# A change to a kernel

A Trainium2 kernel in Tile. Each change is traced through the code before it is run; then its result is given, and at the end why.

## The inputs

From the reference program:

~~~python
D_MODEL = 1024
BATCH = 1
SEQ = 2048
DEPTH = 1
GLA_WIDTH = D_MODEL // 2
DIFF_WIDTH = D_MODEL - GLA_WIDTH
GLA_HEADS = 4
GLA_DV = GLA_WIDTH // GLA_HEADS
GLA_DK = GLA_DV // 2
GLA_QK = GLA_HEADS * GLA_DK
GLA_GATE_RANK = 16
GLA_GATE_NORM = 16.0
GLA_CHUNK = 64
DIFF_HEADS = 4
DIFF_DV = DIFF_WIDTH // DIFF_HEADS
DIFF_DQK = DIFF_DV // 2
DIFF_QK = DIFF_HEADS * 2 * DIFF_DQK
Q_BLOCK = 128
ROPE_THETA = 10000.0
D_FF = 4 * D_MODEL
EPS = 1e-6
N_ADA = 6
PROJ_SIZES = (GLA_QK, GLA_QK, GLA_WIDTH, GLA_GATE_RANK, GLA_WIDTH, DIFF_QK, DIFF_QK, DIFF_WIDTH)
PROJ_WIDTH = sum(PROJ_SIZES)
kernel_name = "hybrid_gla_diffattn_parallel_block"
_drawn_inputs = setup_inputs
def setup_inputs(seed: int = 0) -> dict:
    key = jax.random.key(seed)
    ks = jax.random.split(key, 24)
    f32 = jnp.float32
    def nrm(k, shape, scale):
        return jax.random.normal(k, shape, f32) * scale
    def gain(k, shape):
        return 1.0 + 0.02 * jax.random.normal(k, shape, f32)
    offsets = jax.random.randint(ks[2], (BATCH, 1), 0, 1024, dtype=jnp.int32)
    positions = offsets + jnp.arange(SEQ, dtype=jnp.int32)[None, :]
    return {
        "x": nrm(ks[0], (BATCH, SEQ, D_MODEL), 1.0),
        "c": nrm(ks[1], (BATCH, D_MODEL), 1.0),
        "positions": positions,
        "ada_w": nrm(ks[3], (DEPTH, D_MODEL, N_ADA * D_MODEL), D_MODEL ** -0.5),
        "ada_b": nrm(ks[4], (DEPTH, N_ADA * D_MODEL), 0.02),
        "pre_norm_mix": gain(ks[5], (DEPTH, D_MODEL)),
        "post_norm_mix": gain(ks[6], (DEPTH, D_MODEL)),
        "w_in": nrm(ks[7], (DEPTH, D_MODEL, PROJ_WIDTH), D_MODEL ** -0.5),
        "gla_gate_w": nrm(ks[8], (DEPTH, GLA_GATE_RANK, GLA_QK), GLA_GATE_RANK ** -0.5),
        "gla_gate_b": nrm(ks[9], (DEPTH, GLA_QK), 0.1),
        "gla_norm": gain(ks[10], (DEPTH, GLA_DV)),
        "lambda_q1": nrm(ks[11], (DEPTH, DIFF_DQK), 0.1),
        "lambda_k1": nrm(ks[12], (DEPTH, DIFF_DQK), 0.1),
        "lambda_q2": nrm(ks[13], (DEPTH, DIFF_DQK), 0.1),
        "lambda_k2": nrm(ks[14], (DEPTH, DIFF_DQK), 0.1),
        "diff_norm": gain(ks[15], (DEPTH, DIFF_DV)),
        "w_out": nrm(ks[16], (DEPTH, D_MODEL, D_MODEL), D_MODEL ** -0.5),
        "pre_norm_mlp": gain(ks[17], (DEPTH, D_MODEL)),
        "post_norm_mlp": gain(ks[18], (DEPTH, D_MODEL)),
        "w_up": nrm(ks[19], (DEPTH, D_MODEL, D_FF), D_MODEL ** -0.5),
        "w_down": nrm(ks[20], (DEPTH, D_FF, D_MODEL), D_FF ** -0.5),
    }
def setup_inputs(seed=0):
    import zlib
    import numpy as np
    out = dict(_drawn_inputs(seed))
    spreads = {}
    factors = {'pre_norm_mix': 3.6,
     'post_norm_mix': 4.775,
     'gla_norm': 6.727,
     'lambda_k1': 4.77,
     'lambda_q2': 5.39,
     'lambda_k2': 7.916,
     'diff_norm': 8.0,
     'pre_norm_mlp': 5.91,
     'post_norm_mlp': 6.343}
    for name, (base, spread) in spreads.items():
        noise = np.random.default_rng([zlib.crc32(name.encode()), seed]).standard_normal(out[name].shape)
        drawn = base * np.exp(spread * noise) if base else spread * noise
        out[name] = __import__('jax').numpy.asarray(drawn.astype(out[name].dtype))
    for name, factor in factors.items():
        out[name] = (out[name] * factor).astype(out[name].dtype)
    return out
~~~

## The kernel

This version passes the check below. Parts that the changes do not touch are left out, as marked.

~~~python
import math
from contextlib import ExitStack
import concourse.bass as bass
import concourse.tile as tile
from concourse import mybir
from concourse.masks import make_identity
from concourse._compat import with_exitstack
F32 = mybir.dt.float32
F32R = mybir.dt.float32r
BF16 = mybir.dt.bfloat16
I32 = mybir.dt.int32
AF = mybir.ActivationFunctionType
ALU = mybir.AluOpType
AX = mybir.AxisListType
PSUM = bass.MemoryType.PSUM
DRAM = bass.MemoryType.DRAM
P = 128
S = 2048
D = 1024
NK = D // P
NH = 4
DFF = 4096
EPS = 1e-6
NT = S // 512
NTOK = S // P
LAM_INIT = 0.8 - 0.6 * math.exp(-0.3 * 0)
GNORM = 16.0
NEG = -3.0e38
HALVES = (64, 32, 16, 8, 4, 2, 1)
MIN_DECAY = 1.0e-17
# ... lines 31 to 33 left out
WL = 2
RA = 2.0
RB = 2.0
RC = 1.5
# ... lines 38 to 41 left out
MAGIC = 12582912.0
PI_LO = 3.1415925
# ... lines 44 to 47 left out
):
    nc = tc.nc
    dram = ctx.enter_context(tc.tile_pool(name="dram", bufs=1, space=DRAM))
    const = ctx.enter_context(tc.tile_pool(name="const", bufs=1))
    kS = [dram.tile([4, P, S], F32, name=f"kS{h}") for h in range(2)]
    qS = [dram.tile([4, P, S], F32, name=f"qS{h}") for h in range(2)]
    vS = [dram.tile([P, NTOK, 2, P], F32, name=f"vS{q}") for q in range(2)]
    ropeS = [dram.tile([2, P, 512], F32, name=f"ropeS{t}") for t in range(NT)]
    gvS = [dram.tile([P, 4, 512], F32, name=f"gvS{t}") for t in range(NT)]
    sogS = [dram.tile([P, NH, 512], F32, name=f"sogS{t}") for t in range(NT)]
    mixS = [dram.tile([P, 4, 2 * NH, 2, P], F32, name=f"mixS{t}") for t in range(NT)]
    gtS = [dram.tile([1, D], F32, name=f"gtS{i}") for i in range(2)]
    xnS = [dram.tile([P, 8, NK, P], F32, name=f"xnS{g}") for g in range(2)]
    x1S = [dram.tile([P, D], F32, name=f"x1S{i}") for i in range(NTOK)]
    ident = const.tile([P, P], F32, name="ident")
    make_identity(nc, ident)
    ones = const.tile([P, P], F32, name="ones")
    nc.vector.memset(ones, 1.0)
    tri = const.tile([P, P], F32, name="tri")
# ... lines 67 to 69 left out
    cst = const.tile([P, 4], F32, name="cst")
# ... lines 71 to 75 left out
    ccol = const.tile([P, NK], F32, name="ccol")
    nc.sync.dma_start(ccol, c)
    cols = const.tile([P, 48], F32, name="cols")
    prem = const.tile([P, 2, NK], F32, name="prem")
    postm = const.tile([P, 2, NK], F32, name="postm")
    gnc = const.tile([P, 2], F32, name="gnc")
    gbc = const.tile([P, 2], F32, name="gbc")
    ivf = const.tile([P, 1], F32, name="ivf")
    gw2 = const.tile([32, 2, P], F32, name="gw2")
    lamt = const.tile([P, 4, 64], F32, name="lamt")
# ... lines 86 to 98 left out
    neglam = const.tile([P, 1], F32, name="neglam")
    ebt = const.tile([P, NT, 2, 4], F32, name="ebt")
    def rsqrt_col(pool, ss, n, inv_n, tag):
        y = pool.tile([P, n], F32, tag=tag + "y", name=tag + "y", bufs=2)
        nc.scalar.activation(y, ss, AF.Ln, scale=inv_n, bias=eps_c)
        nc.scalar.activation(y, y, AF.Exp, scale=-0.5)
        v = pool.tile([P, n], F32, tag=tag + "v", name=tag + "v", bufs=2)
        nc.vector.tensor_scalar(v, ss, inv_n, EPS, op0=ALU.mult, op1=ALU.add)
        w = pool.tile([P, n], F32, tag=tag + "w", name=tag + "w", bufs=2)
        nc.vector.tensor_tensor(w, y, y, op=ALU.mult)
        nc.vector.scalar_tensor_tensor(w, w, -0.5, v, op0=ALU.mult, op1=ALU.mult)
        r = pool.tile([P, n], F32, tag=tag + "r", name=tag + "r", bufs=2)
        nc.vector.scalar_tensor_tensor(r, w, 1.5, y, op0=ALU.add, op1=ALU.mult)
        return r
    def load_norm(src, xp, slots, on_act=False):
        xts = []
        ss = xp.tile([P, 4], F32, tag="nss", name="nss", bufs=2)
        for i in range(4):
            xt = xp.tile([P, D], F32, tag=slots[i][0], name="nx", bufs=slots[i][1])
            nc.sync.dma_start(xt, src[i])
            junk = xp.tile([P, D], BF16, tag="njunk", name="njunk", bufs=1)
# ... lines 120 to 128 left out
    def modulate(xts, a1, sh, hi, lo, tp, ttag, tb, pp, ptags):
        for k in range(NK):
            ps = pp.tile([P, 512], F32, tag=ptags[k % len(ptags)], name="ntr",
                         bufs=4 if ptags[k % len(ptags)] == "C" else 2)
            for i in range(4):
                nc.tensor.transpose(ps[:, i * P:(i + 1) * P], xts[i][:, k * P:(k + 1) * P], ident)
            hf = tp.tile([P, 512], F32, tag=ttag, name="nhf", bufs=tb)
            nc.scalar.activation(hf, ps, AF.Identity, bias=sh[:, k:k + 1], scale=a1[:, k:k + 1])
            nc.vector.tensor_copy(hi[:, k, :], hf)
            eng = nc.gpsimd if k % 2 else nc.vector
            eng.tensor_tensor(lo[:, k, :], hf, hi[:, k, :].bitcast(F32), op=ALU.subtract)
    finished = set()
    def attention(tlist, sb, pw, pb, pp, tags, kb_, vb_, lag):
        steps = [(t, h, j) for t in tlist for h in range(NH) for j in range(4)]
        heads, qts, tiles, outs, rsd = {}, {}, {}, {}, {}
        dmask = sb.tile([P, 512], F32, tag="dmask", name="dmask", bufs=1)
# ... lines 145 to 147 left out
        def rot_rows(src, h, n0, n):
            v = src[h // 2].rearrange("g (r m e) s -> (g r) m e s", m=2, e=2)
            return v[:, :, h % 2, n0:n0 + n]
        def load(step):
            t, h, j = step
            if (t, h) not in heads:
                Kc, Vc = [], []
                for ci in range(t + 1):
                    kt = sb.tile([P, 2, 512], F32R, tag="K", name="K", bufs=kb_)
                    nc.sync.dma_start(kt.bitcast(F32), rot_rows(kS, h, ci * 512, 512))
                    vt = sb.tile([P, 4, P], F32, tag="V", name="V", bufs=vb_)
# ... lines 159 to 162 left out
            if (t, h, j // 2) not in qts:
                q0 = 512 * t + 256 * (j // 2)
                qt = sb.tile([P, 2, 2, 256], F32R, tag="q", name="q", bufs=2)
# ... lines 166 to 170 left out
        def qk(step, ci):
# ... lines 172 to 176 left out
            for m in range(2):
                ps = pp.tile([P, 512], F32, tag=tags["S"][0], name="S", bufs=tags["S"][1])
# ... lines 179 to 191 left out
        def softmax(step):
# ... lines 193 to 199 left out
            cf = sb.tile([P, 1], F32, tag="cf", name="cf", bufs=4)
# ... lines 201 to 203 left out
            if (t, h) not in rsd:
                rsd[t, h] = sb.tile([P, 4], F32, tag="rsd", name="rsd", bufs=3)
            nc.vector.tensor_copy(rsd[t, h][:, j:j + 1], sums[:, 1, 0:1])
        queue, tick = [], [0]
        def later(n_, f, *a):
            queue.append((tick[0] + n_, f, a))
        def due():
            for e in [e for e in queue if e[0] <= tick[0]]:
                queue.remove(e)
                e[1](*e[2])
        def turn(step, g):
            t, h, j = step
            pd = tiles[step][0][0]
            nb = 4 * t + j + 1
            kbs = range(4 * g, min(4 * g + 4, nb))
            tp = pp.tile([P, 4, P], F32, tag=tags["T"][0], name="PT", bufs=tags["T"][1])
            for kb in kbs:
                nc.tensor.transpose(tp[:, kb % 4, :], pd[:, kb * P:(kb + 1) * P], ident)
            pt = sb.tile([P, 4, P], F32, tag="PTs", name="PTs", bufs=3)
            nc.scalar.copy(pt[:, 0:len(kbs), :], tp[:, 0:len(kbs), :])
            later(1, pv, step, g, kbs, pt, heads[t, h][1])
        def pv(step, g, kbs, pt, Vc):
            t, h, j = step
            nb = 4 * t + j + 1
            if (t, h) not in outs:
                outs[t, h] = pp.tile([P, 4, P], F32, tag=tags["O"][0], name="O", bufs=tags["O"][1])
            for kb in kbs:
                nc.tensor.matmul(outs[t, h][:, j, :], pt[:, kb % 4, :], Vc[g][:, kb % 4, :], start=(kb == 0),
                                 stop=(kb == nb - 1))
            if j == 3 and kbs[-1] == nb - 1:
                norm(t, h)
        def norm(t, h):
            ops, rs1 = outs.pop((t, h)), rsd.pop((t, h))
            ss = sb.tile([P, 4], F32, tag="dss", name="dss", bufs=2)
            for j in range(4):
                junk = sb.tile([P, P], BF16, tag="djunk", name="djunk", bufs=1)
                nc.scalar.activation(junk, ops[:, j, :], AF.Square, scale=rs1[:, j:j + 1], accum_out=ss[:, j:j + 1])
            rr = rsqrt_col(sb, ss, 4, 1.0 / P, "dr")
            nc.vector.tensor_tensor(rr, rr, rs1, op=ALU.mult)
            on = sb.tile([P, 4, P], F32, tag="don", name="don", bufs=1)
            nc.vector.tensor_tensor(on, ops, rr.unsqueeze(2).broadcast_to([P, 4, P]), op=ALU.mult)
            later(5, finish, t, h, on)
        def finish(t, h, on):
            finished.add((t, h))
            gps = pp.tile([P, 4, P], F32, tag=tags["T"][0], name="dps", bufs=tags["T"][1])
            for j in range(4):
                nc.tensor.transpose(gps[:, j, :], on[:, j, :], ident)
            mo = sb.tile([P, 4, 2, P], F32R, tag="dmo", name="dmo", bufs=1)
            nc.scalar.activation(mo[:, :, 0, :], gps, AF.Copy, scale=gnc[:, 1:2])
            nc.vector.scalar_tensor_tensor(mo[:, :, 1, :], gps, gnc[:, 1:2], mo[:, :, 0, :].bitcast(F32),
                                           op0=ALU.mult, op1=ALU.subtract)
            nc.gpsimd.dma_start(mixS[t][:, :, NH + h, :, :], mo.bitcast(F32))
        n = len(steps)
        for s in range(n + lag):
            cur = steps[s] if s < n else None
            old = steps[s - lag] if s >= lag else None
            if cur is not None:
                for a in range(3):
                    load(steps[min(s + a, n - 1)])
                tiles[cur] = ([sb.tile([P, pw], F32, tag="P", name="P", bufs=pb) for _ in range(2)],
                              [sb.tile([P, 4], F32, tag="nm", name="nm", bufs=8) for _ in range(2)],
                              sb.tile([P, 2, 2], F32, tag="sums", name="sums", bufs=4))
# ... lines 266 to 285 left out
    sb = c0.enter_context(tc.tile_pool(name="p0", bufs=2, side="left"))
    sg = cG.enter_context(tc.tile_pool(name="p0g", bufs=2, side="right"))
    cps = ExitStack()
    pp = cps.enter_context(tc.tile_pool(name="p0ps", bufs=1, space=PSUM))
    def ps_proj(name):
        return pp.tile([P, 512], F32, tag="A", name=name, bufs=2)
    def tA(name, dt=F32, shape=(P, 512)):
        return sb.tile(list(shape), dt, tag="tA", name=name, bufs=8)
    nc.scalar.preload_act_table_set("natural_log_exp_and_others")
    ca = const.tile([P, NK], F32, name="ca")
# ... lines 296 to 299 left out
    def rope_tables():
        angs = []
        for t in range(NT):
            pi = tA("posi", I32)
            nc.sync.dma_start(pi, pos[:, t * 512:(t + 1) * 512].partition_broadcast(P))
            ang = sg.tile([P, 512], F32, tag="nx", name="ang", bufs=4)
# ... lines 306 to 315 left out
        for t in range(NT):
            sn = sb.tile([P, 512], F32, tag="sinT", name="sn", bufs=2)
            tc.keep_in_program_order(nc.scalar.activation(sn, angs[t], AF.Sin))
            cn = sb.tile([P, 512], F32, tag="cosT", name="cn", bufs=2)
# ... lines 320 to 324 left out
    def ada_chunk(j, acc=None):
        if acc is None:
            acc = sb.tile([P, D], F32, tag="adacc", name="adacc", bufs=1)
        for k in range(NK):
            raw = sb.tile([P, D], F32, tag="wraw", name="adaraw", bufs=3)
            nc.sync.dma_start(raw, ada_w[k * P:(k + 1) * P, j * D:(j + 1) * D])
            if k == 0:
                nc.vector.tensor_scalar(acc, raw, ca[:, 0:1], None, op0=ALU.mult)
            else:
                nc.vector.scalar_tensor_tensor(acc, raw, ca[:, k:k + 1], acc, op0=ALU.mult, op1=ALU.add)
            yield
        return acc
    def ada_cols(j, acc=None):
        acc = yield from ada_chunk(j, acc)
        ps = ps_proj("adaps")
        for b in range(NK):
            nc.tensor.matmul(ps[:, b:b + 1], acc[:, b * P:(b + 1) * P], ones[:, 0:1], start=True, stop=True)
        nc.vector.tensor_tensor(cols[:, j * NK:(j + 1) * NK], cols[:, j * NK:(j + 1) * NK], ps[:, 0:NK], op=ALU.add)
    def ada_gate(j, g):
        yield from ada_cols(j)
        gc = tA("gcol", F32, (P, NK))
        nc.vector.tensor_tensor(gc, cols[:, j * NK:(j + 1) * NK], postm[:, g, :], op=ALU.mult)
        yield
        ps = ps_proj("gtps")
        nc.tensor.transpose(ps[0:NK, 0:P], gc, ident)
        gr = tA("grow", F32, (NK, P))
        nc.vector.tensor_copy(gr, ps[0:NK, 0:P])
        nc.gpsimd.dma_start(gtS[g].rearrange("o (k p) -> (o k) p", p=P), gr)
    def make_a1(i, j):
        nc.vector.scalar_tensor_tensor(prem[:, i, :], cols[:, j * NK:(j + 1) * NK], 1.0, prem[:, i, :],
                                       op0=ALU.add, op1=ALU.mult)
    def ada_rest():
        yield from ada_gate(2, 0)
        yield from ada_cols(4)
        yield from ada_cols(3)
        make_a1(1, 4)
        yield from ada_gate(5, 1)
    def run(g, n=None):
        while n is None or n > 0:
            if next(g, run) is run:
                return False
            n = None if n is None else n - 1
        return True
    hT = {}
    NX = ([("nx", 4)] * 4, [("gin", 2), ("gin", 2), ("onm", 1), ("mo", 1)])
    def load_x(t):
        return load_norm([x[t * 512 + i * P:t * 512 + (i + 1) * P, :] for i in range(4)], sg, NX[t % 2], t == 0)
    def norm_in(t, xts=None, ptags="C"):
        hi = sb.tile([P, NK, 512], F32R, tag="hThi", name="hThi", bufs=2)
        lo = sb.tile([P, NK, 512], F32R, tag="hTlo", name="hTlo", bufs=2)
        xts = xts or load_x(t)
        modulate(xts, prem[:, 0, :], cols[:, 0:NK], hi, lo, sb, "tA", 8, pp, ptags)
        hT[t] = (hi, lo)
    def split_w(p, pool, nb, eng=nc.vector):
        whi, wlo = [], []
        for hf in range(2):
            raw = pool.tile([P, 4, 256], F32, tag="wraw", name="wraw", bufs=nb)
            nc.sync.dma_start(raw, w_in[p, :, 4 * hf:4 * hf + 4, :])
            wh = pool.tile([P, 4, 256], F32R, tag="whi", name="whi", bufs=nb)
            wl = pool.tile([P, 4, 256], F32R, tag="wlo", name="wlo", bufs=nb)
            nc.scalar.copy(wh, raw)
            eng.tensor_tensor(wl, raw, wh.bitcast(F32), op=ALU.subtract)
            whi += [wh[:, k, :] for k in range(4)]
            wlo += [wl[:, k, :] for k in range(4)]
        return whi, wlo
# ... lines 390 to 394 left out
    sh_a = ada_cols(0, sb.tile([P, 4, 256], F32, tag="whi", name="adacc", bufs=3).rearrange("p a b -> p (a b)"))
# ... lines 396 to 399 left out
    def gla_consts(pool, lraw):
        nc.sync.dma_start(lraw, w_lr)
        lw1 = pool.tile([P, NK, 32], F32R, tag="lw1", name="lw1", bufs=1)
        lw2 = pool.tile([P, NK, 32], F32R, tag="lw2", name="lw2", bufs=1)
# ... lines 404 to 407 left out
        rst = pool.tile([P, 512], F32, tag="rst", name="rst", bufs=1)
# ... lines 409 to 411 left out
        for i in range(2):
            st = pool.tile([P, 2, 2, P], F32, tag=f"state{i}", name=f"state{i}", bufs=1)
# ... lines 414 to 416 left out
    glac = gla_consts(sg, sb.tile([P, NK, 16], F32, tag="wraw", name="lraw", bufs=3))
# ... lines 418 to 420 left out
    lam_s = sb.tile([P, 2], F32, tag="lam_s", name="lam_s", bufs=1)
# ... lines 422 to 427 left out
    def load_w(p):
        if p != 2 and p != 3:
            run(rest, 2)
        return split_w(p, sb, 3)
    def proj_t(w, cb, t):
        ps = ps_proj("projt")
        whi, wlo = w
        hi, lo = hT[t]
        cs = slice(cb * P, (cb + 1) * P)
        for k in range(NK):
            nc.tensor.matmul(ps, whi[k][:, cs], hi[:, k, :], start=(k == 0), stop=False)
            nc.tensor.matmul(ps, whi[k][:, cs], lo[:, k, :], start=False, stop=False)
            nc.tensor.matmul(ps, wlo[k][:, cs], hi[:, k, :], start=False, stop=(k == NK - 1))
        return ps
    def proj_n(w, t, i2):
        ps = ps_proj("projn")
        whi, wlo = w
        hi, lo = hT[t]
        for i in range(2):
            o = ps[:, i * 256:(i + 1) * 256]
            tk = slice((2 * i2 + i) * P, (2 * i2 + i + 1) * P)
            for k in range(NK):
                nc.tensor.matmul(o, hi[:, k, tk], whi[k], start=(k == 0), stop=False)
                nc.tensor.matmul(o, hi[:, k, tk], wlo[k], start=False, stop=False)
                nc.tensor.matmul(o, lo[:, k, tk], whi[k], start=False, stop=(k == NK - 1))
        return ps
    def gate_scan(t, consts, pool, ta):
# ... lines 455 to 460 left out
        lrT = pool.tile([32, 512], F32, tag="lrT", name="lrT", bufs=1)
# ... lines 462 to 474 left out
    def gates(t):
        for j, b16 in gate_scan(t, glac, sg, tA):
            nc.vector.tensor_scalar(b16, b16, MIN_LOG16, None, op0=ALU.max)
            e1 = sg.tile([P, 512], F32, tag="qd", name="qd", bufs=4)
            e2 = sg.tile([P, 512], F32, tag="kd", name="kd", bufs=4)
            nc.scalar.activation(e1, b16, AF.Exp, scale=1.0 / GNORM)
            nc.scalar.activation(e2, b16, AF.Exp, scale=-1.0 / GNORM)
            nc.vector.tensor_copy(ebt[:, t, j, :], e1.rearrange("p (c n) -> p c n", n=P)[:, :, P - 1])
            E[t, j], Ei[t, j] = e1, e2
    def gla_proj(ts2):
        for q in range(2):
            w = load_w(2 + q)
            run(rope, 1)
            for t in ts2:
                if q == 0 and t % 2:
                    norm_in(t)
                    gates(t)
# ... lines 492 to 519 left out
    def gla_in(ck, pool, nb):
        t, ci = ck // 4, ck % 4
        gin = pool.tile([P, 2, 512], F32, tag="gin", name="gin", bufs=nb)
        gv, sog = gin[:, 0, :], gin[:, 1, :].rearrange("p (h n) -> p h n", h=NH)
        nc.sync.dma_start(gv, gvS[t][:, ci, :])
        nc.sync.dma_start(sog, sogS[t][:, :, ci * P:(ci + 1) * P])
        return gv, sog
    def gla_mix(qd, kdT, AT, gv, state, tag):
        ops = pp.tile([P, NH, P], F32, tag=tag, name="ops", bufs=2)
        for j in range(2):
            for hh in range(2):
                nc.tensor.matmul(ops[:, 2 * j + hh, :], qd[j], state[:, j, hh, :], start=True, stop=False)
                nc.tensor.matmul(ops[:, 2 * j + hh, :], AT[:, j, hh, :],
                                 gv[:, (2 * j + hh) * P:(2 * j + hh + 1) * P], start=False, stop=True)
        ups = pp.tile([P, 2, 2, P], F32, tag="C", name="ups", bufs=4)
        for j in range(2):
            nc.tensor.matmul(ups[:, j, :, :], kdT[:, j * P:(j + 1) * P], gv[:, 256 * j:256 * j + 256],
                             start=True, stop=True)
        return ops, ups
    def gla_norm_out(ops, pool):
        ss = pool.tile([P, NH], F32, tag="gss", name="gss", bufs=2)
        for h in range(NH):
            junk = pool.tile([P, P], BF16, tag="gjunk", name="gjunk", bufs=1)
            nc.scalar.activation(junk, ops[:, h, :], AF.Square, accum_out=ss[:, h:h + 1])
        rr = rsqrt_col(pool, ss, NH, 1.0 / P, "gr")
        onm = pool.tile([P, 2, NH, P], F32, tag="onm", name="onm", bufs=1)
        on = onm[:, 0, :, :]
        nc.vector.tensor_tensor(on, ops, rr.unsqueeze(2).broadcast_to([P, NH, P]), op=ALU.mult)
        return onm
    def gla_store(ck, onm, sog, pool):
        on, mf = onm[:, 0, :, :], onm[:, 1, :, :]
        gps = pp.tile([P, NH, P], F32, tag="C", name="gps", bufs=4)
        for h in range(NH):
            nc.tensor.transpose(gps[:, h, :], on[:, h, :], ident)
        nc.vector.scalar_tensor_tensor(mf, gps, gnc[:, 0:1], sog, op0=ALU.mult, op1=ALU.mult)
        mo = pool.tile([P, NH, 2, P], F32R, tag="mo", name="mo", bufs=1)
        nc.vector.tensor_copy(mo[:, :, 0, :], mf)
        nc.vector.tensor_tensor(mo[:, :, 1, :], mf, mo[:, :, 0, :].bitcast(F32), op=ALU.subtract)
        nc.gpsimd.dma_start(mixS[ck // 4][:, ck % 4, 0:NH, :, :], mo.bitcast(F32))
    def gla(ts2):
        states = glac[3]
        for ck in range(4 * ts2[0], 4 * ts2[0] + 8):
# ... lines 562 to 564 left out
            tps = pp.tile([P, 256], F32, tag="C", name="tps", bufs=4)
            for j in range(2):
                nc.tensor.transpose(tps[:, j * P:(j + 1) * P], Ei[t, j][:, cs], ident)
            kdT = sg.tile([P, 256], F32, tag="kdT", name="kdT", bufs=2)
            nc.scalar.copy(kdT, tps)
            AT = sg.tile([P, 2, 2, P], F32, tag="AT", name="AT", bufs=2)
            for hh in range(2):
                sps = pp.tile([P, 2, P], F32, tag="C", name="sps", bufs=4)
# ... lines 573 to 588 left out
    def gla_any(tq, gn, gcon, masks):
        def ta(name):
            return gn.tile([P, 512], F32, tag=name, name=name, bufs=2)
        hi = gn.tile([P, NK, 512], F32R, name="hThi")
        lo = gn.tile([P, NK, 512], F32R, name="hTlo")
# ... lines 594 to 598 left out
        for p, dst, sc in ((0, qr, 0.125), (1, kr, 1.0)):
            w = split_w(p, gn, 2)
            for j in range(2):
                d = gn.tile([P, 512], F32, tag=f"raw{p}{j}", name="raw")
# ... lines 603 to 605 left out
        for ck in range(4 * tq, 4 * tq + 4):
            cs = slice((ck % 4) * P, (ck % 4 + 1) * P)
            gv, sog = gla_in(ck, gn, 1)
            AT = gn.tile([P, 2, 2, P], F32, tag="AT", name="AT")
            kdT = gn.tile([P, 256], F32, tag="kdT", name="kdT")
            tps = pp.tile([P, 256], F32, tag="C", name="tps", bufs=4)
            qd, eb = [], []
            for j in range(2):
                b = b16s[j][:, cs]
                def scores(qq, kk, mask, first):
                    for hh in range(2):
                        r = slice(64 * hh, 64 * hh + 64)
                        sps = pp.tile([P, P], F32, tag="C", name="sps", bufs=4)
                        nc.tensor.matmul(sps, kk[r], qq[r], start=True, stop=True)
                        if first:
                            nc.vector.tensor_tensor(AT[:, j, hh, :], sps, mask, op=ALU.mult)
                        else:
                            tm = gn.tile([P, P], F32, tag="tm", name="tm", bufs=2)
                            nc.vector.tensor_tensor(tm, sps, mask, op=ALU.mult)
                            nc.vector.tensor_tensor(AT[:, j, hh, :], AT[:, j, hh, :], tm, op=ALU.add)
                scores(qr[j][:, cs], kr[j][:, cs], ident, True)
                for i, h in enumerate(HALVES):
                    e = gn.tile([P, P // (2 * h), 2 * h], F32, tag="e", name="e", bufs=2)
# ... lines 629 to 634 left out
                    qe = gn.tile([P, P], F32, tag="qe", name="qe", bufs=2)
                    ke = gn.tile([P, P], F32, tag="ke", name="ke", bufs=2)
# ... lines 637 to 639 left out
                d = gn.tile([P, P], F32, tag="e", name="d", bufs=2)
# ... lines 641 to 644 left out
                q_ = gn.tile([P, P], F32, tag=f"qdec{j}", name="qdec")
                nc.scalar.activation(q_, b, AF.Exp, scale=1.0 / GNORM)
                b_ = gn.tile([P, 1], F32, tag=f"ebc{j}", name="ebc")
# ... lines 648 to 660 left out
    def diff_proj(ts2):
        cosT, sinT = {}, {}
        for t in ts2:
            cosT[t] = sb.tile([P, 512], F32, tag="cosT", name="cosT", bufs=2)
            sinT[t] = sb.tile([P, 512], F32, tag="sinT", name="sinT", bufs=2)
            nc.sync.dma_start(cosT[t], ropeS[t][0])
            nc.sync.dma_start(sinT[t], ropeS[t][1])
        for p in range(4):
# ... lines 669 to 671 left out
            for t in ts2:
# ... lines 673 to 680 left out
                fa, fb = fab
                r1, r2, r3 = tA("r1"), tA("r2"), tA("r3")
                nc.gpsimd.tensor_tensor(r2, fb, sinT[t], op=ALU.mult)
                nc.gpsimd.tensor_tensor(r3, fb, cosT[t], op=ALU.mult)
                nc.vector.tensor_tensor(r1, fa, cosT[t], op=ALU.mult)
                nc.vector.tensor_tensor(r1, r1, r2, op=ALU.subtract)
                nc.vector.tensor_tensor(fa, fa, sinT[t], op=ALU.mult)
                nc.vector.tensor_tensor(fb, fa, r3, op=ALU.add)
                for g, src in ((0, r1), (1, fb)):
                    hi = sb.tile([P, 512], F32R, tag="rhi", name="rhi", bufs=2)
                    lo = sb.tile([P, 512], F32R, tag="rlo", name="rlo", bufs=2)
                    nc.vector.tensor_copy(hi, src)
                    nc.vector.tensor_tensor(lo, src, hi.bitcast(F32), op=ALU.subtract)
                    tk = slice(t * 512, (t + 1) * 512)
                    nc.gpsimd.dma_start(dst[p % 2][g, :, tk], hi.bitcast(F32))
                    nc.gpsimd.dma_start(dst[p % 2][2 + g, :, tk], lo.bitcast(F32))
                yield
        for q in range(2):
# ... lines 699 to 719 left out
    dp, ga = diff_proj((2, 3)), gla((2, 3))
    while run(ga, GA1):
        run(dp, 1)
    cG.close()
    fm = const.tile([P, 1], F32, name="fm")
    nc.vector.tensor_reduce(fm, ebt.rearrange("p a b c -> p (a b c)"), axis=AX.X, op=ALU.min)
    nc.vector.tensor_scalar(fm, fm, MIN_DECAY, None, op0=ALU.is_lt)
    fps = pp.tile([P, 512], F32, tag="A", name="fps", bufs=2)
    nc.tensor.matmul(fps[0:1, 0:1], fm, ones[:, 0:1], start=True, stop=True)
    fi = const.tile([1, 1], I32, name="fi")
    nc.vector.tensor_copy(fi, fps[0:1, 0:1])
    cA = ExitStack()
    sa = cA.enter_context(tc.tile_pool(name="pA0", bufs=2, side="right", reuse_waits="tile"))
    atags = {"S": ("C", 4), "O": ("D", 2), "T": ("C", 4)}
    at = attention((0, 1), sa, 1024, 6, pp, atags, 3, 3, 2)
    while run(dp, 1):
        run(at, AT0)
    run(rest)
    c0.close()
    with tc.tile_pool(name="gc", bufs=1, side="left", reuse_waits="tile") as gc:
        flag = nc.values_load(fi[0:1, 0:1], min_val=0, max_val=P)
        with tc.If(flag > 0):
            gcon = gla_consts(gc, gc.tile([P, NK, 16], F32, name="lraw"))
            masks = gc.tile([P, len(HALVES), P], F32, name="masks")
# ... lines 744 to 754 left out
    sw = c1.enter_context(tc.tile_pool(name="p1w", bufs=2, side="left", reuse_waits="tile"))
    gtg = sw.tile([P, D], F32, tag="gtg", name="gtg", bufs=1)
    nc.gpsimd.dma_start(gtg, gtS[0].partition_broadcast(P))
    wohi, wolo, woraw = [], [], []
    def load_wo(k):
        raw = sw.tile([P, D], F32, tag="wx", name="woraw", bufs=3)
        nc.gpsimd.dma_start(raw, w_out[k * P:(k + 1) * P, :])
        woraw.append(raw)
    for k in range(3):
        load_wo(k)
    for k in range(NK):
        run(at, WL)
        wh = sw.tile([P, D], F32R, tag=f"wohi{k}", name="wohi", bufs=1)
        wl = sw.tile([P, D], F32R, tag=f"wolo{k}", name="wolo", bufs=1)
# ... lines 769 to 774 left out
    def out_proj(tiles):
        for tk in tiles:
            assert all((tk // 4, h) in finished for h in range(NH))
            mx = sw.tile([P, 2 * NH, 2, P], F32R, tag="mx", name="mx", bufs=2)
            for ks in (slice(0, 7), slice(7, 8)) if tk >= 12 else (slice(0, 8),):
                nc.sync.dma_start(mx[:, ks].bitcast(F32), mixS[tk // 4][:, tk % 4, ks])
            xt = sw.tile([P, D], F32, tag="wx", name="wxt", bufs=3)
            nc.sync.dma_start(xt, x[tk * P:(tk + 1) * P, :])
            yps = []
            yt = sw.tile([P, D], F32, tag="wx", name="wyt", bufs=3)
            ss = sw.tile([P, 2], F32, tag="wss", name="wss", bufs=2)
            for b in range(2):
                yp = pp.tile([P, 512], F32, tag=("C" if tk > 12 and tk % 2 else "A"), name="Y",
                             bufs=4 if tk > 12 and tk % 2 else 2)
                cs = slice(512 * b, 512 * b + 512)
                for k in range(NK):
                    nc.tensor.matmul(yp, mx[:, k, 0, :], wohi[k][:, cs], start=(k == 0), stop=False)
                    nc.tensor.matmul(yp, mx[:, k, 0, :], wolo[k][:, cs], start=False, stop=False)
                    nc.tensor.matmul(yp, mx[:, k, 1, :], wohi[k][:, cs], start=False, stop=(k == NK - 1))
                    yield
                junk = sw.tile([P, 512], BF16, tag="wjunk", name="wjunk", bufs=1)
                nc.scalar.activation(junk, yp, AF.Square, accum_out=ss[:, b:b + 1])
                if b == 0:
                    nc.scalar.copy(yt[:, cs], yp)
                    yp = yt[:, cs]
                yps.append(yp)
            s1 = sw.tile([P, 1], F32, tag="ws1", name="ws1", bufs=2)
            nc.vector.tensor_tensor(s1, ss[:, 0:1], ss[:, 1:2], op=ALU.add)
            r = rsqrt_col(sw, s1, 1, 1.0 / D, "wr")
            for b in range(2):
                cs = slice(512 * b, 512 * b + 512)
                nc.vector.scalar_tensor_tensor(yt[:, cs], yps[b], r, gtg[:, cs], op0=ALU.mult, op1=ALU.mult)
            eng = nc.vector if tk >= 11 else nc.gpsimd
            eng.tensor_tensor(xt, xt, yt, op=ALU.add)
            nc.gpsimd.dma_start(x1S[tk], xt)
            s2 = sw.tile([P, 1], F32, tag="ws2", name="ws2", bufs=2)
            nc.scalar.activation(yt, xt, AF.Square, accum_out=s2)
            r2 = rsqrt_col(sw, s2, 1, 1.0 / D, "wq")
            nc.vector.tensor_scalar(yt, xt, r2, None, op0=ALU.mult)
            nc.gpsimd.dma_start(xnS[tk // 8][:, tk % 8], yt.rearrange("p (k c) -> p k c", c=P))
    OP = {1: 0, 2: 1, 3: 2, 5: 3, 7: 4, 6: 5, 4: 6}
    NP_ = 16
    hS = [dram.tile([P, 7, 4, 512], F32, name=f"hS{g}") for g in range(2)]
    uS = [dram.tile([P, 7, 2, 512], F32, name=f"uS{p}") for p in range(NP_)]
    wdS = [dram.tile([P, 3, 512], F32, name=f"wdS{p}") for p in range(NP_)]
    TOKS = (0, 4, 1, 5, 2, 6, 3, 7) + tuple(range(8, 16))
    def prep_first(pool, tag):
        for n in range(16):
            i, k = n // 4, n % 4
            while len(wsteps) < 32 * (i + 1) + 4:
                yield
            raw = pool.tile([P, 2, 2, P], F32, tag="prq", name="xnq", bufs=2)
            for j in range(2):
                nc.gpsimd.dma_start(raw[:, j], xnS[0][:, 4 * j + i].rearrange("p (e k) c -> p e k c", e=2)[:, :, k, :])
            for _ in range(3):
                yield
            ps = pp.tile([P, 2, 2, P], F32, tag=tag, name="ntr", bufs=4)
            for e in range(2):
                for j in range(2):
                    nc.tensor.transpose(ps[:, e, j, :], raw[:, j, e, :], ident)
            bt = pool.tile([P, 2, 2, P], F32, tag="prq", name="hBq", bufs=2)
            for e in range(2):
                kk = k + 4 * e
                nc.scalar.activation(bt[:, e], ps[:, e], AF.Identity, bias=cols[:, 24 + kk:25 + kk],
                                     scale=prem[:, 1, kk:kk + 1])
            tt = pool.tile([P, 4, P], F32, tag="prq", name="hTq", bufs=2)
            cs = slice(P * i, P * i + P)
            b4 = bt.rearrange("p i j c -> p (i j) c")
            nc.vector.tensor_tensor(tt[:, 0:2], bt[:, :, 1, :], b4[:, 0:2], op=ALU.subtract)
            nc.vector.tensor_tensor(tt[:, 2], b4[:, 3], tt[:, 0], op=ALU.subtract)
            nc.vector.tensor_tensor(tt[:, 3], b4[:, 2], tt[:, 2], op=ALU.subtract)
            nc.gpsimd.dma_start(hS[0][:, 0, k, cs], b4[:, 0])
            nc.gpsimd.dma_start(hS[0][:, 1:3, k, cs], b4[:, 2:4])
            nc.gpsimd.dma_start(hS[0][:, 3:7, k, cs], tt)
            for _ in range(2):
                yield
    TB = 11
    op = out_proj(TOKS[:TB])
    def interleave(at, first, rate, later, pre=None):
        due, i = 0.0, 0
        while run(at, 1):
            due += rate if i < first else later
            while due >= 1.0:
                if len(wsteps) == 16 * TB or not ready(TOKS[len(wsteps) // 16]):
                    due = 0.0
                    break
                run(op, 1)
                wsteps.append(1)
                due -= 1.0
            if pre is not None:
                run(pre, 1)
            i += 1
    wsteps = []
    def ready(tk):
        return all((tk // 4, h) in finished for h in range(NH))
    interleave(at, 0, RA, RA)
    cA.close()
    cA = ExitStack()
    sa = cA.enter_context(tc.tile_pool(name="pA1", bufs=2, side="right", reuse_waits="tile"))
# ... lines 874 to 880 left out
    sq = cQ.enter_context(tc.tile_pool(name="p2q", bufs=1, side="right", reuse_waits="tile"))
    c2 = ExitStack()
    sh = c2.enter_context(tc.tile_pool(name="p2h", bufs=2, side="right", reuse_waits="tile"))
    def prep_tile(name, shape, dt=F32):
        return sh.tile(shape, dt, tag="prep", name=name, bufs=3)
    def prep_step(g, k, hf, pp, ptags):
        raw = prep_tile("xnr", [P, 2, 2, 2, P])
        for j in range(2):
            nc.sync.dma_start(raw[:, j], xnS[g][:, 4 * j + 2 * hf:4 * j + 2 * hf + 2].rearrange(
                "p t (e k) c -> p t e k c", e=2)[:, :, :, k, :])
        bt = prep_tile("hB", [P, 2, 2, 256])
        for e in range(2):
            ps = pp.tile([P, 512], F32, tag=ptags[e][0], name="ntr", bufs=ptags[e][1])
# ... lines 894 to 910 left out
    WORD = (1, 6, 5, 2, 7, 3, 4)
    opseq = [(g, i) for g in range(2) for i in WORD]
    def fetch_op(m):
        g, i = opseq[m]
        hsrc[m] = [prep_tile("hsrc", [P, 2, 512]) for _ in range(2)]
        for kp in range(2):
            nc.sync.dma_start(hsrc[m][kp], hS[g][:, OP[i], 2 * kp:2 * kp + 2, :])
    def split_op(m):
        g, i = opseq[m]
        ph, pl = {1: (sq, sq), 6: (sq, sh), 5: (sh, sh)}.get(i) or (sm, sm)
        hi = ph.tile([P, 4, 512], F32R, tag=f"hhi{i}", name="hhi", bufs=1)
        lo = pl.tile([P, 4, 512], F32R, tag=f"hlo{i}", name="hlo", bufs=1)
        for kp, src in enumerate(hsrc.pop(m)):
            ks = slice(2 * kp, 2 * kp + 2)
            nc.scalar.copy(hi[:, ks], src)
            nc.vector.tensor_tensor(lo[:, ks], src, hi[:, ks].bitcast(F32), op=ALU.subtract)
        hop[i] = (hi, lo)
    wraw = {}
    def load_w1(p, which):
        i, j = which
        t = sh.tile([P, 512], F32, tag=f"wA{i}{j}", name=f"wA{i}{j}", bufs=4 if which == (2, 2) else 2)
        nc.sync.dma_start(t, w_up[2 * p + i - 1][:, 4 * (j - 1):4 * j, :].rearrange("p a b -> p (a b)"))
        wraw[p, which] = t
        if which != (2, 1):
            wraw[p, {(1, 1): 1, (1, 2): 2, (2, 2): 4}[which]] = t
    def sums_w(p):
        a11, a21, a22 = wraw[p, (1, 1)], wraw[p, (2, 1)], wraw[p, (2, 2)]
        s1 = sh.tile([P, 512], F32, tag="wS1", name="wS1", bufs=2)
        s2 = sh.tile([P, 512], F32, tag="wS2", name="wS2", bufs=2)
        nc.vector.tensor_tensor(s1, a21, a22, op=ALU.add)
        nc.vector.tensor_tensor(s2, s1, a11, op=ALU.subtract)
        nc.vector.tensor_tensor(a21, a11, a21, op=ALU.subtract)
        wraw[p, 5], wraw[p, 6], wraw[p, 7] = s1, s2, a21
    wsp = {}
    def split_w1(p, i):
        src = wraw[p, i]
        hi = sh.tile([P, 4, P], F32R, tag="wuhi", name="wuhi", bufs=3)
        lo = sh.tile([P, 4, P], F32R, tag="wulo", name="wulo", bufs=3)
        fl = lambda t: t.rearrange("p a b -> p (a b)")
        nc.scalar.copy(fl(hi), src)
        nc.vector.tensor_tensor(fl(lo), src, fl(hi).bitcast(F32), op=ALU.subtract)
        wsp[p, i] = (hi, lo)
        if i == 2:
            nc.vector.tensor_tensor(src, src, wraw[p, 6], op=ALU.subtract)
            wraw[p, 3] = src
    BLOCKS = ((1, 1), (2, 1), (2, 2), (1, 2))
# ... lines 957 to 979 left out
    pp = c3.enter_context(tc.tile_pool(name="p2ps", bufs=1, space=PSUM, reuse_waits="tile"))
    sm = c3.enter_context(tc.tile_pool(name="p2m", bufs=2, side="left", reuse_waits="tile"))
    def tile5(tag, bufs):
        return sm.tile([P, 512], F32, tag=tag, name=tag, bufs=bufs)
    live = {}
    def relu2(p, g, dst, src, o):
        nc.scalar.activation(dst, src, AF.Relu)
        nc.scalar.activation(dst, dst, AF.Square)
        nc.gpsimd.dma_start(uS[p][:, o, g, :], dst)
    def up_out(g, p, i):
        X, Y, V = (live.get((p, n)) for n in "XYV")
# ... lines 991 to 1006 left out
        elif i == 3:
            c12 = tile5("c", 2)
            nc.vector.tensor_tensor(c12, live[p, "u2"], V, op=ALU.add)
            nc.scalar.activation(c12, c12, AF.Relu)
            nc.scalar.activation(c12, c12, AF.Square)
            t1, t2, t3 = tile5("t", 3), tile5("t2", 2), tile5("t", 3)
            nc.vector.tensor_tensor(t1, c12, live[p, "c11"], op=ALU.subtract)
# ... lines 1014 to 1025 left out
    BANK = {1: ("X", True), 2: ("X", False), 6: ("Y", True), 7: ("Y", False), 4: ("Y", False), 5: ("V", True),
            3: ("V", False)}
    n = len(usteps)
    ready_ops = {}
    prep_todo = [(k, hf) for k in range(4) for hf in range(2)]
    for s, (g, c, wi, p) in enumerate(usteps):
# ... lines 1032 to 1035 left out
        if p % 2 == 0:
            m = 7 * g + wi if c == 0 else (wi if c == NP_ // 2 - 1 and g == 0 else None)
            for ahead, f in ((2, split_op), (3, fetch_op)):
                if m is not None and m + ahead < 14 and (m + ahead >= 7 * (g + 1)) == (c > 0):
                    f(m + ahead)
        nxt = (c + 1) * 2 + p % 2 if c < NP_ // 2 - 1 else (p % 2 if g == 0 else None)
        if nxt is not None:
            for at, w in ((3, (1, 1)), (4, (2, 2)), (5, (2, 1)), (6, (1, 2))):
                if wi == at:
# ... lines 1045 to 1048 left out
        if first:
            live[p, nm] = pp.tile([P, 512], F32, tag="m", name="up" + nm, bufs=7)
# ... lines 1051 to 1053 left out
        for k in range(4):
            nc.tensor.matmul(ps, whi[:, k, :], hi[:, k, :], start=(first and k == 0), stop=False, skip_group_check=not first)
            nc.tensor.matmul(ps, whi[:, k, :], lo[:, k, :], start=False, stop=False, skip_group_check=not first)
            nc.tensor.matmul(ps, wlo[:, k, :], hi[:, k, :], start=False, stop=(k == 3), skip_group_check=not first)
        up_out(g, p, i)
        if g == 0 and c >= 1 and wi in (2, 5) and p % 2 == 0 and prep_todo:
            prep_step(1, *prep_todo.pop(0), pp, (("ntr", 1), ("ntr", 1)))
        if (g, c, wi, p) == (1, NP_ // 2 - 1, 3, NP_ - 1):
# ... lines 1062 to 1066 left out
            wq = sq.tile([P, 4, 512], F32R, tag="hhi6", name="wq", bufs=1)
        if (g, c, wi) == (1, NP_ // 2 - 1, 5):
            d = p % 2
            uq = sq.tile([P, 4, 512], F32R, tag=("hhi1", "hlo1")[d], name="uq", bufs=1)
            for hi, lo, src in ((wq[:, 2 * d, :], wq[:, 2 * d + 1, :], wr[:, d]), (uq[:, 0:2], uq[:, 2:4], ur[d])):
                nc.scalar.copy(hi, src)
                nc.vector.tensor_tensor(lo, src, hi.bitcast(F32), op=ALU.subtract)
            uq = uq.rearrange("p a b -> p (a b)")
            ready_ops[d] = (uq[:, 0:1024], uq[:, 1024:2048], wq[:, 2 * d, :], wq[:, 2 * d + 1, :])
    assert not prep_todo
    c3.close()
    c2.close()
    c4 = ExitStack()
    pp = c4.enter_context(tc.tile_pool(name="p3ps", bufs=1, space=PSUM, reuse_waits="tile"))
    sd = c4.enter_context(tc.tile_pool(name="p3r", bufs=2, side="right", reuse_waits="tile"))
    sf = c4.enter_context(tc.tile_pool(name="p3f", bufs=2, side="left", reuse_waits="tile"))
    gtg = sf.tile([P, D], F32, tag="gtg", name="gtg", bufs=1)
    nc.sync.dma_start(gtg, gtS[1].partition_broadcast(P))
    def wd_block(p, f, dh, tag="wds"):
        t = sd.tile([P, 512], F32, tag=tag, name=tag, bufs=4)
        r0 = (2 * p + f) * P
        nc.sync.dma_start(t, w_down[r0:r0 + P, 512 * dh:512 * dh + 512])
        return t
    def wd_sum(p, at, tag="wds"):
        t = sd.tile([P, 512], F32, tag=tag, name=tag, bufs=4)
        nc.sync.dma_start(t, wdS[p][:, at, :])
        return t
    def wd_store(p, at, t):
        nc.gpsimd.dma_start(wdS[p][:, at, :], t)
    def down_w(i, p):
        if i in (1, 2):
            wt = wd_block(p, i - 1, 0)
            if (i == 1) == (p % 2 == 1 and p > 1):
                a11 = wt if i == 1 else wd_block(p, 0, 0, "wdx")
                a21 = wd_block(p, 0, 1, "wdx")
# ... lines 1102 to 1108 left out
        elif i in (7, 4):
            wt = wd_sum(p, 0) if i == 7 else wd_block(p, 1, 1)
            if p % 2 == 0:
                q = p // 2 + (8 if i == 4 else 0)
                a12, s2 = wd_block(q, 1, 0, "wdx"), wd_sum(q, 1, "wdx")
                nc.vector.tensor_tensor(a12, a12, s2, op=ALU.subtract)
                wd_store(q, 2, a12)
        elif i == 5:
# ... lines 1117 to 1122 left out
    def down_ops(i, p, gs):
        nt = 512 * len(gs)
        us = sd.tile([P, 1024], F32, tag="us", name="us", bufs=4)
        nc.sync.dma_start(us[:, :nt].rearrange("p (g c) -> p g c", g=len(gs)), uS[p][:, OP[i], gs[0]:gs[0] + len(gs), :])
        wt = down_w(i, p)
        if len(gs) == 2:
            uhi = sd.tile([P, 1024], F32R, tag="uhi", name="uhi", bufs=3)
            ulo = sd.tile([P, 1024], F32R, tag="ulo", name="ulo", bufs=3)
        else:
            uhi = sf.tile([P, 512], F32R, tag="p1", name="uhi2", bufs=8)
            ulo = sf.tile([P, 512], F32R, tag="p1", name="ulo2", bufs=8)
        whi = sd.tile([P, 512], F32R, tag="dnhi", name="dnhi", bufs=5)
        wlo = sd.tile([P, 512], F32R, tag="dnlo", name="dnlo", bufs=5)
# ... lines 1136 to 1140 left out
    DORD = (1, 2, 6, 7, 4, 5, 3)
# ... lines 1142 to 1144 left out
    def tok(t, j):
        return 8 * (t // 4) + 4 * j + t % 4
    def load_x1(ti):
        x1t[ti] = sf.tile([P, D], F32, tag="x1t", name="x1t", bufs=3)
        nc.sync.dma_start(x1t[ti], x1S[ti])
    def half_sq(ti, b):
        if ti not in fss:
            fss[ti] = sf.tile([P, 2], F32, tag="fss", name="fss", bufs=9)
        junk = sf.tile([P, 512], BF16, tag="fjunk", name="fjunk", bufs=1)
        nc.scalar.activation(junk, ya[ti][:, 512 * b:512 * b + 512], AF.Square, accum_out=fss[ti][:, b:b + 1])
    def gate(ti, b):
        y = ya[ti][:, 512 * b:512 * b + 512]
        nc.vector.tensor_tensor(y, y, gtg[:, 512 * b:512 * b + 512], op=ALU.mult)
    def root(ti):
        ss = fss.pop(ti)
        s1 = sf.tile([P, 1], F32, tag="fs1", name="fs1", bufs=2)
        nc.vector.tensor_tensor(s1, ss[:, 0:1], ss[:, 1:2], op=ALU.add)
        fr[ti] = rsqrt_col(sf, s1, 1, 1.0 / D, "fr")
    def final(ti):
        xt, y, r = x1t.pop(ti), ya.pop(ti), fr.pop(ti)
        for cs in ((slice(512, D), slice(0, 512)) if ti == NTOK - 1 else (slice(0, D),)):
            nc.vector.scalar_tensor_tensor(xt[:, cs], y[:, cs], r, xt[:, cs], op0=ALU.mult, op1=ALU.add)
            nc.sync.dma_start(out[ti * P:(ti + 1) * P, cs], xt[:, cs])
    def down_out(i, t):
        bank = banks[t]
        if i == 1:
            keep["p1", t] = sf.tile([P, 512], F32, tag="p1", name="dp1", bufs=8)
            nc.scalar.copy(keep["p1", t], bank)
        elif i == 2:
            ti = tok(t, 0)
            ya[ti] = sf.tile([P, D], F32, tag="ya", name="ya", bufs=9)
            nc.scalar.copy(ya[ti][:, 0:512], bank)
            half_sq(ti, 0)
        elif i in (6, 7):
            n_ = "u2" if i == 6 else "u3"
            keep[n_, t] = sf.tile([P, 512], F32, tag=n_, name="d" + n_, bufs=8)
# ... lines 1181 to 1185 left out
        elif i == 5:
            ti = tok(t, 1)
            ya[ti] = sf.tile([P, D], F32, tag="ya", name="ya", bufs=9)
# ... lines 1189 to 1194 left out
    def matmuls(s, t, ops):
        i, p, gs = dsteps[s]
        uhi, ulo, whi, wlo = ops
        first, last, on = p == 0 and i in (1, 6, 5), p == NP_ - 1, i not in (1, 6, 5)
        if first:
            banks[t] = pp.tile([P, 512], F32, tag=f"d{t}", name="dn", bufs=1)
        tk = slice((t - 4 * gs[0]) * P, (t - 4 * gs[0]) * P + P)
        nc.tensor.matmul(banks[t], uhi[:, tk], whi, start=first, stop=False, skip_group_check=on)
        nc.tensor.matmul(banks[t], uhi[:, tk], wlo, start=False, stop=False, skip_group_check=on)
        nc.tensor.matmul(banks[t], ulo[:, tk], whi, start=False, stop=last, skip_group_check=on)
        if last:
            down_out(i, t)
    AHEAD, TAIL = 2, 4
# ... lines 1208 to 1210 left out
    after = {}
    def at_step(s, f, *a):
        after.setdefault(s, []).append((f, a))
# ... lines 1214 to 1258 left out
_INV_FREQ = [
# ... lines 1260 to 1282 left out
    def rot(a):
        return a.reshape(D, 2, 2, 2, 2, 32).transpose(0, 1, 4, 5, 3, 2).reshape(D, 512)
# ... lines 1285 to 1298 left out
_INS = ["x", "c", "pos", "inv_freq", "ada_w", "ada_b", "pre_mix", "post_mix", "w_in", "w_lr", "gate_w",
        "gate_b", "gla_norm", "lams", "diff_norm", "w_out", "pre_mlp", "post_mlp", "w_up", "w_down"]
_OUTS = [((2048, 1024), "float32")]
def kernel(**inputs):
# ... lines 1303 to 1310 left out
    for name in _INS:
        a = laid[name]
        arrays[f"in_{name}_dram"] = a
        args.append(nc.dram_tensor(f"in_{name}_dram", a.shape, _mybir.dt.from_np(a.dtype), kind="ExternalInput").ap())
    for i, (shape, dtype) in enumerate(_OUTS):
        dt = _mybir.dt.from_np(_np.dtype(dtype))
        args.append(nc.dram_tensor(f"out_{i}_dram", shape, dt, kind="ExternalOutput").ap())
# ... lines 1318 to 1323 left out
~~~

## The check

Each version is built for the chip and then run in the instruction-level simulator with its race detector on. The run must end, and the outputs must be finite and agree with the reference within bounds. A version can fail by a data race, a semaphore race, a deadlock, NaN or inf, wrong values, a read of memory that it has not written, or a refusal by the build. The simulator fills memory that was never written with NaN and refuses most reads of bytes that still belong to an earlier tile. Tile gives a tile its slot at its first write; tiles of one tag take their slots in the order in which the code first writes them, while other ready work may be reordered; a deadlock over slots is found when the kernel is built. The race detector takes semaphore waits and drains, with what follows from them, as order. Queue order serves between TensorE's matmuls and transposes, except in the row-tile case below; on another engine it does not order a compute instruction's write after an earlier compute instruction's read, whatever the distance. It also counts as data races, when nothing orders them, two engines on one PSUM bank and 32-partition quadrant, reads included; two matmuls from different row tiles of one tiling mode into one bank and quadrant; and two Pool instructions in which different Q7 cores both read or both write the same 16 partitions, the cores being counted from each operand's start partition. A wait on an engine's compute instruction covers its earlier compute instructions. Most reads of SBUF or PSUM bytes last written under another tensor's name are refused, padding included.

## Change 1, to the kernel above

~~~diff
--- before.py
+++ after.py
@@ -773,6 +773,13 @@
         if k + 3 < NK:
             load_wo(k + 3)
     def out_proj(tiles):
+        def second_norm(tk, xt, yt):
+            s2 = sw.tile([P, 1], F32, tag="ws2", name="ws2", bufs=2)
+            nc.scalar.activation(yt, xt, AF.Square, accum_out=s2)
+            r2 = rsqrt_col(sw, s2, 1, 1.0 / D, "wq")
+            nc.vector.tensor_scalar(yt, xt, r2, None, op0=ALU.mult)
+            nc.gpsimd.dma_start(xnS[tk // 8][:, tk % 8], yt.rearrange("p (k c) -> p k c", c=P))
+        rest_ = None
         for tk in tiles:
             assert all((tk // 4, h) in finished for h in range(NH))
             mx = sw.tile([P, 2 * NH, 2, P], F32R, tag="mx", name="mx", bufs=2)
@@ -781,7 +788,6 @@
             xt = sw.tile([P, D], F32, tag="wx", name="wxt", bufs=3)
             nc.sync.dma_start(xt, x[tk * P:(tk + 1) * P, :])
             yps = []
-            yt = sw.tile([P, D], F32, tag="wx", name="wyt", bufs=3)
             ss = sw.tile([P, 2], F32, tag="wss", name="wss", bufs=2)
             for b in range(2):
                 yp = pp.tile([P, 512], F32, tag=("C" if tk > 12 and tk % 2 else "A"), name="Y",
@@ -791,10 +797,14 @@
                     nc.tensor.matmul(yp, mx[:, k, 0, :], wohi[k][:, cs], start=(k == 0), stop=False)
                     nc.tensor.matmul(yp, mx[:, k, 0, :], wolo[k][:, cs], start=False, stop=False)
                     nc.tensor.matmul(yp, mx[:, k, 1, :], wohi[k][:, cs], start=False, stop=(k == NK - 1))
+                    if rest_ is not None and (b, k) == (0, 4):
+                        second_norm(*rest_)
+                        rest_ = None
                     yield
                 junk = sw.tile([P, 512], BF16, tag="wjunk", name="wjunk", bufs=1)
                 nc.scalar.activation(junk, yp, AF.Square, accum_out=ss[:, b:b + 1])
                 if b == 0:
+                    yt = sw.tile([P, D], F32, tag="wx", name="wyt", bufs=3)
                     nc.scalar.copy(yt[:, cs], yp)
                     yp = yt[:, cs]
                 yps.append(yp)
@@ -807,11 +817,8 @@
             eng = nc.vector if tk >= 11 else nc.gpsimd
             eng.tensor_tensor(xt, xt, yt, op=ALU.add)
             nc.gpsimd.dma_start(x1S[tk], xt)
-            s2 = sw.tile([P, 1], F32, tag="ws2", name="ws2", bufs=2)
-            nc.scalar.activation(yt, xt, AF.Square, accum_out=s2)
-            r2 = rsqrt_col(sw, s2, 1, 1.0 / D, "wq")
-            nc.vector.tensor_scalar(yt, xt, r2, None, op0=ALU.mult)
-            nc.gpsimd.dma_start(xnS[tk // 8][:, tk % 8], yt.rearrange("p (k c) -> p k c", c=P))
+            rest_ = (tk, xt, yt)
+        second_norm(*rest_)
     OP = {1: 0, 2: 1, 3: 2, 5: 3, 7: 4, 6: 5, 4: 6}
     NP_ = 16
     hS = [dram.tile([P, 7, 4, 512], F32, name=f"hS{g}") for g in range(2)]
~~~

### Trace

1. Hunks in order.
 - A nested `second_norm(tk, xt, yt)` holds the old tail: `s2` (tag "ws2"), Square into `yt`, `rsqrt_col` ("wq"), `yt = xt * r2`, the store to `xnS[tk // 8][:, tk % 8]`. `rest_ = None` starts the generator.
 - `yt` (tag "wx", 3 slots) is no longer requested beside `xt`.
 - `second_norm(*rest_)` is issued in the next token at `(b, k) == (0, 4)`, after its three matmuls and before `yield`.
 - `yt` is requested before its first write, `nc.scalar.copy(yt[:, cs], yp)`.
 - The tail is replaced by `rest_ = (tk, xt, yt)`; one `second_norm` follows the loop.

2. Slots of "wx". First-write order is unchanged: xt0, yt0, xt1, yt1, xt2. Taking xt0 in slot 0: yt0 in 1, xt1 in 2, yt1 in 0, xt2 in 1. Does yt1 wait for a reader issued after it? Its slot needs xt0 released; the last reads of xt0 are the `x1S` store and `second_norm(0)`, issued at k=4 of token 1, while yt1 is written after k=7. xt2 needs yt0 released, whose last reader is the store in that same `second_norm(0)`. Middle and last tokens repeat this, and the trailing call serves the last. No slot cycle.

3. Operands and names. `yt` is set in the b=0 pass and used afterwards. `second_norm` receives its own `xt` and `yt` as arguments, so rebinding in the next token does not alter them. Engines and shapes are those of the old tail. `ws2` and the "wq" columns keep one use per token in the same order. PSUM banks "A" and "C" are not touched by the moved block.

4. Who reads `xnS`, and when is that read issued? `prep_first` waits by a host-side count: `while len(wsteps) < 32 * (i + 1) + 4: yield`. It then issues loads of `xnS[0][:, 4 * j + i]` for j = 0, 1. With `TOKS = (0, 4, 1, 5, ...)`, i=0 needs tokens 0 and 4, the first two processed.

5. Count of `wsteps`. Each `run(op, 1)` goes to one `yield`; each token has 2 x 8 = 16. Run 1 issues token 0, b=0, k=0; run 16 ends at b=1, k=7; run 17 issues token 0's tail plus k=0 of token 1. Thus run 33 issues the old tail of token 4 and k=0 of token 1 (the third processed). Run 36 issues k=3; run 37 issues k=4. Before the change the `xnS` store of token 4 was issued in run 33, four before the threshold. After it the store comes in run 37. The threshold 36 lets the load through one run early.

6. Can the count rest at exactly a threshold when `run(pre, 1)` is called? It runs after the inner loop, once per attention yield. The call with `pre` is left out, so its rates are not certain. With the printed RB = 2.0 and a start at 16 (token 4 is held by `ready` until t=1 is finished), counts go 18, 20, ..., 36: hit. With 1.5 from 16 they go 17, 19, 20, ..., 35, 37: missed.

7. The last group, i=3, needs 132 and tokens 3 and 7. At 128 the loop tests `ready(TOKS[8])`, token 8, needing t=2 finished; until then `due = 0.0` and break. If it stalls there, rate 2.0 gives 130, 132, and rate 1.5 gives 129, 131, 132: both stop at 132, while the store of token 7 comes in run 133. The middle groups may find the count already past their thresholds: four n take 20 turns, 40 runs at rate 2.0.

8. Would dependency tracking repair this? It orders accesses in the order they are issued. A load issued before the store has no earlier writer for that token's columns of `xnS[0]`; the later store becomes a write after a read. The load therefore takes unwritten DRAM bytes, NaN in the simulator.

9. Remaining places. `prep_step` for group 1 comes in the up phase; the second `out_proj` call is left out, but its trailing `second_norm` ends the generator. Bodies of attention, prep_step, load_norm and down_w are partly left out and not needed here.

10. Forecast: slots and operands hold, but the moved store falls one run after the threshold of `prep_first`. With the plausible counts 36 or 132, the `xnS` load is issued before its only writer, a read of memory never written; NaN downstream would be its consequence. The residual doubt is the unseen call's rates.

Verdict before the run: it reads memory that it has not written, or goes out of bounds (chance of passing: 14 in 100).

### Result

The version produced NaN or inf.

~~~text
NonfiniteError: xnS0_84 has 32768 nan elements, 100%
~~~

## Trying a fix

Step 5 found it: at a threshold of 36, 68, 100 or 132 the store is one run away. The message's 32768 elements equal 128 x 2 x 128, one `raw[:, j]` load from `xnS[0]`, entirely unwritten. Issuing at k=3 puts the store in the threshold's own run.

~~~diff
--- before.py
+++ after.py
@@ -798,5 +798,5 @@
                     nc.tensor.matmul(yp, mx[:, k, 0, :], wolo[k][:, cs], start=False, stop=False)
                     nc.tensor.matmul(yp, mx[:, k, 1, :], wohi[k][:, cs], start=False, stop=(k == NK - 1))
-                    if rest_ is not None and (b, k) == (0, 4):
+                    if rest_ is not None and (b, k) == (0, 3):
                         second_norm(*rest_)
                         rest_ = None
~~~

`second_norm` now precedes the yields of runs 36, 68, 100 and 132, and `wsteps` grows only after each run, so every `prep_first` load follows its stores and Tile orders them. The thresholds stay unchanged. `yt` still gets its slot after the deferred reads are issued, so "wx" forms no cycle. The remaining risk is a left-out caller that counts runs differently, or a second fault hidden by the NaN; both seem small. Chance of passing: 90 in 100.

The patched version passed the check.

The patch cures the fault and keeps the deferral; the passing run confirms the order in the simulator, and it was not run on a chip. It issues `second_norm` one k step earlier, so three matmuls fewer come before it. No slack remains: run 36 both issues the store and meets the threshold. The try's "left-out caller" was a risk, not a finding: the call of `interleave` with `pre` is not printed, and the pass does not show which counts were met.

## Why change 1 failed

The code decides the case: Tile orders accesses as they are issued, so a load must be issued after its writer. Before the change, the second token's store came in run 33, three runs before `prep_first` could pass its first gate; the other groups had the same margin. A chip would be harmed too (not run): by the same program order it would transpose, scale and shift whatever bytes the DRAM holds.

The trace in hindsight. The forecast was right on the cause, and steps 5 and 8 decided it. Step 5 is false in "four before the threshold": the old store in run 33 came three before 36. It is also false in giving run 17 the k=0 of token 1: the second token processed is token 4, and token 1 is the third. Step 10 named the unwritten read rightly; the check reported it as NaN in the `xnS` data that the load reads, before any NaN downstream. Steps 6 and 7 rested on the left-out call of `interleave` with `pre`; the failing result settles that some turn fell short of the store, not which count it met. The pass of the patched version bears out the one missing run.

To carry over. When a producer's store moves later inside a generator, recount in which `run` it is now issued, and compare that with every host-side count that gates its readers, since a load issued before the write has nothing to wait for.
